# A change to a kernel

A Trainium2 kernel in Tile for eight cores. Each change is traced through the code before it is run; then its result is given, and at the end why.

## The reference

~~~python
import jax, jax.numpy as jnp
from jax import lax
import numpy as np
D_MODEL = 1024
BATCH = 1
SEQ = 256
DEPTH = 2
N_META = 16
D_MIX = D_MODEL
POOL_WIDTH = D_MIX // 4
POOL_WINDOWS = (2, 4, 8, 16)
POOL_GROUP = POOL_WIDTH // len(POOL_WINDOWS)
CONV_WIDTH = D_MIX // 4
CONV_K = 3
GLA_WIDTH = D_MIX // 2
GLA_HEADS = 4
GLA_DV = GLA_WIDTH // GLA_HEADS
GLA_DK = GLA_DV // 2
GLA_KW = GLA_HEADS * GLA_DK
GLA_GATE_RANK = 16
GLA_TAU = 16.0
GLA_CHUNK = 64
D_FF = 2816
FFN_RESID = 0.5
EPS = 1e-6
PROJ_SIZES = (POOL_WIDTH, CONV_WIDTH, CONV_WIDTH, CONV_WIDTH, GLA_KW, GLA_KW, GLA_WIDTH, GLA_GATE_RANK, GLA_WIDTH)
D_PROJ = sum(PROJ_SIZES)
kernel_name = 'hymba_pool_conv_gla_macaron_block'
def rms_norm(x, g):
    xf = x.astype(jnp.float32)
    y = xf * lax.rsqrt(jnp.mean(xf * xf, axis=-1, keepdims=True) + EPS)
    return (y * g.astype(jnp.float32)).astype(x.dtype)
def swiglu(h, w_gate, w_up, w_down):
    return (jax.nn.silu(h @ w_gate) * (h @ w_up)) @ w_down
def pool_mixer(p, w_group, scale):
    B, L, _ = p.shape
    pg = p.reshape(B, L, len(POOL_WINDOWS), POOL_GROUP).astype(jnp.float32)
    csum = jnp.cumsum(pg, axis=1)
    pos = jnp.arange(1, L + 1, dtype=jnp.float32)
    outs = []
    for i, w in enumerate(POOL_WINDOWS):
        ci = csum[:, :, i]
        prev = jnp.pad(ci, ((0, 0), (w, 0), (0, 0)))[:, :L]
        cnt = jnp.minimum(pos, float(w))[None, :, None]
        outs.append((ci - prev) / cnt - pg[:, :, i])
    m = jnp.stack(outs, axis=2).astype(p.dtype)
    y = jnp.einsum('blgc,gcd->blgd', m, w_group)
    return y.reshape(B, L, POOL_WIDTH) * scale
def conv_mixer(gate_b, gate_c, u, w_conv):
    z = gate_c * u
    y = lax.conv_general_dilated(
        z, w_conv[:, None, :].astype(z.dtype), window_strides=(1,),
        padding=[(CONV_K - 1, 0)], dimension_numbers=('NWC', 'WIO', 'NWC'),
        feature_group_count=CONV_WIDTH)
    return gate_b * y
def gla_mixer(q, k, v, g_low, out_gate, w_g2, b_g2, norm_g):
    B, L, _ = q.shape
    out_dtype = q.dtype
    f32 = jnp.float32
    log_a = jax.nn.log_sigmoid((g_low @ w_g2 + b_g2).astype(f32)) / GLA_TAU
    pad_front = (-N_META) % GLA_CHUNK
    Lp = L + pad_front
    n_chunks = Lp // GLA_CHUNK
    def to_chunks(t, d):
        t = jnp.pad(t.astype(f32), ((0, 0), (pad_front, 0), (0, 0)))
        t = t.reshape(B, n_chunks, GLA_CHUNK, GLA_HEADS, d)
        return t.transpose(1, 0, 3, 2, 4)
    qc = to_chunks(q, GLA_DK) * (GLA_DK ** -0.5)
    kc = to_chunks(k, GLA_DK)
    vc = to_chunks(v, GLA_DV)
    gc = to_chunks(log_a, GLA_DK)
    causal = jnp.tril(jnp.ones((GLA_CHUNK, GLA_CHUNK), dtype=bool))
    def step(S, inp):
        qi, ki, vi, gi = inp
        b = jnp.cumsum(gi, axis=2)
        inter = jnp.einsum('bhtd,bhde->bhte', qi * jnp.exp(b), S)
        diff = b[:, :, :, None, :] - b[:, :, None, :, :]
        decay = jnp.exp(jnp.where(causal[:, :, None], diff, -jnp.inf))
        scores = jnp.einsum('bhtd,bhsd,bhtsd->bhts', qi, ki, decay)
        intra = jnp.einsum('bhts,bhse->bhte', scores, vi)
        b_last = b[:, :, -1:, :]
        S = S * jnp.exp(b_last[:, :, 0, :])[..., None] + jnp.einsum(
            'bhsd,bhse->bhde', ki * jnp.exp(b_last - b), vi)
        return S, inter + intra
    S0 = jnp.zeros((B, GLA_HEADS, GLA_DK, GLA_DV), f32)
    _, o = lax.scan(step, S0, (qc, kc, vc, gc))
    o = o.transpose(1, 0, 3, 2, 4).reshape(B, Lp, GLA_HEADS, GLA_DV)[:, pad_front:]
    o = o * lax.rsqrt(jnp.mean(o * o, axis=-1, keepdims=True) + EPS)
    o = o * norm_g.reshape(GLA_HEADS, GLA_DV).astype(f32)
    o = o.reshape(B, L, GLA_WIDTH) * jax.nn.silu(out_gate.astype(f32))
    return o.astype(out_dtype)
def setup_float32(seed: int = 0) -> dict:
    key = jax.random.key(0)
    ks = jax.random.split(key, 22)
    f32 = jnp.float32
    nrm = lambda k, shape, s: jax.random.normal(k, shape, f32) * s
    gain = lambda k, shape: 1.0 + 0.02 * jax.random.normal(k, shape, f32)
    return {
        'x': nrm(ks[0], (BATCH, SEQ, D_MODEL), 1.0),
        'meta': nrm(ks[1], (N_META, D_MODEL), 1.0),
        'ffn1_pre': gain(ks[2], (DEPTH, D_MODEL)),
        'ffn1_post': gain(ks[3], (DEPTH, D_MODEL)),
        'ffn1_wg': nrm(ks[4], (DEPTH, D_MODEL, D_FF), D_MODEL ** -0.5),
        'ffn1_wu': nrm(ks[5], (DEPTH, D_MODEL, D_FF), D_MODEL ** -0.5),
        'ffn1_wd': nrm(ks[6], (DEPTH, D_FF, D_MODEL), D_FF ** -0.5),
        'mix_pre': gain(ks[7], (DEPTH, D_MODEL)),
        'mix_post': gain(ks[8], (DEPTH, D_MODEL)),
        'w_in': nrm(ks[9], (DEPTH, D_MODEL, D_PROJ), D_MODEL ** -0.5),
        'pool_w': nrm(ks[10], (DEPTH, len(POOL_WINDOWS), POOL_GROUP, POOL_GROUP), POOL_GROUP ** -0.5),
        'pool_scale': gain(ks[11], (DEPTH, POOL_WIDTH)),
        'conv_w': nrm(ks[12], (DEPTH, CONV_K, CONV_WIDTH), CONV_K ** -0.5),
        'gla_w2': nrm(ks[13], (DEPTH, GLA_GATE_RANK, GLA_KW), GLA_GATE_RANK ** -0.5),
        'gla_b2': nrm(ks[14], (DEPTH, GLA_KW), 0.01),
        'gla_norm': gain(ks[15], (DEPTH, GLA_WIDTH)),
        'w_out': nrm(ks[16], (DEPTH, D_MIX, D_MODEL), D_MIX ** -0.5),
        'ffn2_pre': gain(ks[17], (DEPTH, D_MODEL)),
        'ffn2_post': gain(ks[18], (DEPTH, D_MODEL)),
        'ffn2_wg': nrm(ks[19], (DEPTH, D_MODEL, D_FF), D_MODEL ** -0.5),
        'ffn2_wu': nrm(ks[20], (DEPTH, D_MODEL, D_FF), D_MODEL ** -0.5),
        'ffn2_wd': nrm(ks[21], (DEPTH, D_FF, D_MODEL), D_FF ** -0.5),
    }
def reference_float32(x, meta, ffn1_pre, ffn1_post, ffn1_wg, ffn1_wu, ffn1_wd,
              mix_pre, mix_post, w_in, pool_w, pool_scale, conv_w,
              gla_w2, gla_b2, gla_norm, w_out,
              ffn2_pre, ffn2_post, ffn2_wg, ffn2_wu, ffn2_wd):
    B = x.shape[0]
    h = jnp.concatenate(
        [jnp.broadcast_to(meta.astype(x.dtype)[None], (B, N_META, D_MODEL)), x], axis=1)
    split_idx = np.cumsum(PROJ_SIZES)[:-1].tolist()
    for l in range(DEPTH):
        f = swiglu(rms_norm(h, ffn1_pre[l]), ffn1_wg[l], ffn1_wu[l], ffn1_wd[l])
        h = h + FFN_RESID * rms_norm(f, ffn1_post[l])
        a = rms_norm(h, mix_pre[l])
        proj = a @ w_in[l]
        p_pool, c_b, c_c, c_u, g_q, g_k, g_v, g_low, g_out = jnp.split(proj, split_idx, axis=-1)
        y_pool = pool_mixer(p_pool, pool_w[l], pool_scale[l])
        y_conv = conv_mixer(c_b, c_c, c_u, conv_w[l])
        y_gla = gla_mixer(g_q, g_k, g_v, g_low, g_out, gla_w2[l], gla_b2[l], gla_norm[l])
        mix = jnp.concatenate([y_pool, y_conv, y_gla], axis=-1) @ w_out[l]
        h = h + rms_norm(mix, mix_post[l])
        f = swiglu(rms_norm(h, ffn2_pre[l]), ffn2_wg[l], ffn2_wu[l], ffn2_wd[l])
        h = h + FFN_RESID * rms_norm(f, ffn2_post[l])
    return h[:, N_META:]
_drawn_inputs = setup_float32
def setup_float32(seed=0):
    import zlib
    import numpy as np
    out = dict(_drawn_inputs(seed))
    spreads = {}
    factors = {'ffn1_post': 3.232,
     'mix_post': 2.691,
     'pool_scale': 12.181,
     'gla_b2': 8.0,
     'gla_norm': 13.593,
     'ffn2_pre': 4.072,
     'ffn2_post': 16.417}
    for name, (base, spread) in spreads.items():
        noise = np.random.default_rng([zlib.crc32(name.encode()), seed]).standard_normal(out[name].shape)
        drawn = base * np.exp(spread * noise) if base else spread * noise
        out[name] = __import__('jax').numpy.asarray(drawn.astype(out[name].dtype))
    for name, factor in factors.items():
        out[name] = (out[name] * factor).astype(out[name].dtype)
    return out
def setup_inputs():
    return {k: jnp.asarray(v).astype(jnp.bfloat16) for k, v in setup_float32(0).items()}
def reference(**inputs):
    out = reference_float32(**{k: v.astype(jnp.float32) for k, v in inputs.items()})
    return jax.tree.map(lambda v: v.astype(jnp.bfloat16), out)
~~~

## The kernel

This version passes the check below. Parts that the changes do not touch are left out, as marked.

~~~python
import bisect
import heapq
import ml_dtypes
import numpy as np
import concourse.bass as bass
from concourse import mybir
BF = mybir.dt.bfloat16
F32 = mybir.dt.float32
AF = mybir.ActivationFunctionType
OP = mybir.AluOpType
GROUPS = [list(range(8))]
EPS = 1e-6
D = 1024
T = 17
NH = 8 * T
C = 68
HID = 352
MT = [(0, 128), (128, 128), (256, 96)]
def input_shard_spec():
    c8 = ("core_a", "core_b", "hbm")
    c4 = ("core_a", "core_b")
    return {
        "ffn1_wg": (None, None, c8), "ffn1_wu": (None, None, c8), "ffn1_wd": (None, c8, None),
        "ffn2_wg": (None, None, c8), "ffn2_wu": (None, None, c8), "ffn2_wd": (None, c8, None),
        "pool_w": (None, c4, "hbm", None), "pool_scale": (None, c4),
        "conv_w": (None, None, c8), "gla_w2": (None, None, c4), "gla_b2": (None, c4),
        "gla_norm": (None, c8),
    }
class Sched:
    def __init__(self):
        self.ops, self.lw, self.rd, self.avail = [], {}, {}, {}
        self.alt = {}
    def op(self, eng, dur, fn, r=(), w=(), lat=0.13, early=0.0, fill=None, alt=None):
        eng = eng if isinstance(eng, tuple) else (eng,)
        i = len(self.ops)
        self.alt[i] = {e: (alt or {}).get(e, (dur, lat)) for e in eng}
        deps, t0 = set(), 0.0
        for k in r:
            if k in self.lw:
                deps.add(self.lw[k])
            if k not in self.lw:
                t0 = max(t0, self.avail.get(k, 0.0))
        for k in w:
            if k in self.lw:
                deps.add(self.lw[k])
            deps.update(self.rd.get(k, ()))
        deps.discard(i)
        for k in w:
            self.lw[k] = i
            self.rd[k] = []
        for k in r:
            self.rd.setdefault(k, []).append(i)
        self.nm = getattr(self, "nm", {})
        self.nm[i] = "_".join(str(x) for x in list(w)[0]) if w and isinstance(list(w)[0], tuple) else ""
        self.ops.append((eng, dur, fn, deps, lat, t0, early, fill))
    def place(self, prio):
        ops, succ = self.ops, self.succ
        n = len(ops)
        left = [len(o[3]) for o in ops]
        rdy = [o[5] for o in ops]
        heap = [(-prio[i], i) for i in range(n) if left[i] == 0]
        heapq.heapify(heap)
        busy = {}
        start, on = [0.0] * n, [None] * n
        end = 0.0
        while heap:
            _, i = heapq.heappop(heap)
            engs, alt = ops[i][0], self.alt[i]
            best = None
            for e in engs:
                iv = busy.setdefault(e, [(-1.0, self.free[e])] if e in self.free else [])
                t = rdy[i]
                k = bisect.bisect_right(iv, (t, 1e9))
                if k and iv[k - 1][1] > t:
                    t = iv[k - 1][1]
                while k < len(iv) and iv[k][0] < t + alt[e][0]:
                    t = iv[k][1]
                    k += 1
                if best is None or t + sum(alt[e]) < best[0] - 1e-9:
                    best = (t + sum(alt[e]), t, e, k)
            _, t, e, k = best
            dur, lat = alt[e]
            busy[e].insert(k, (t, t + dur))
            start[i], on[i] = t, e
            end = max(end, t + dur + lat)
            for j in succ[i]:
                left[j] -= 1
                rdy[j] = max(rdy[j], t + dur + lat)
                if left[j] == 0:
                    heapq.heappush(heap, (-prio[j], j))
        return end, start, on
    def run(self, tries=3000):
        ops = self.ops
        n = len(ops)
        self.succ = [[] for _ in range(n)]
        for i, o in enumerate(ops):
            for d in o[3]:
                self.succ[d].append(i)
        bl = [0.0] * n
        for i in range(n - 1, -1, -1):
            bl[i] = ops[i][1] + ops[i][4] + max([bl[j] for j in self.succ[i]], default=0.0)
        rng = np.random.RandomState(1)
        best, pr = self.place(bl), np.array(bl)
        for q in range(tries):
            c = pr.copy()
            k = rng.randint(1, 1 + (4, 16, 64)[q % 3])
            idx = rng.randint(0, n, k)
            c[idx] += rng.randn(k) * (0.5, 2.0, 6.0)[q // 3 % 3]
            r = self.place(c.tolist())
            if r[0] <= best[0]:
                best, pr = r, c
        self.end, start, on = best
        print("model end", self.end, "path", max(bl))
        for i in sorted(range(n), key=lambda i: start[i]):
            if ops[i][1] == 0.8:
                print("SEND", start[i], self.nm[i])
        order = sorted((start[i] - ops[i][6], start[i], i) for i in range(n))
        pe_t = 0.9
        for _, st, i in order:
            o = ops[i]
            if on[i] == "pe":
                if o[7] is not None and st - pe_t > 0.12:
                    o[7]((st - pe_t - 0.05) * (0.65 if st < 5 else 1))
                pe_t = st + o[1]
            o[2](on[i])
def kernel(tc, ins, outs):
    nc = tc.nc
    out = outs[0]
    pid_s = nc.sync.partition_id()
    V, S, G = nc.vector, nc.scalar, nc.gpsimd
    def bc(ap, n):
        return ap.unsqueeze(2).to_broadcast([ap.shape[0], ap.shape[1], n])
    sel_np = np.zeros((8, C, 2, 2 * T), np.float32)
    inv_np = np.zeros((8, 32, NH), np.float32)
    tap_np = np.zeros((8, 2, 32, 9), np.float32)
    for r in range(8):
        for j in range(2):
            for i in range(T):
                t = T * r + i - C * j
                if 0 <= t < C:
                    sel_np[r, t, j, i] = 1.0
        w = 2 << (r // 2)
        inv_np[r] = w / np.minimum(np.arange(NH) + 1, w)
        tap = np.where(np.arange(16) < w, 1.0 / w, 0.0)
        tap_np[r, 0, :, 8] = tap[0]
        tap_np[r, 1, :, 8] = tap[8]
        tap[0] -= 1.0
        tap_np[r, :, :, 0:8] = tap.reshape(2, 1, 8)
    sel_d = nc.inline_tensor(sel_np.astype(ml_dtypes.bfloat16), name="sel_tab")
    inv_d = nc.inline_tensor(inv_np, name="inv_tab")
    tap_d = nc.inline_tensor(tap_np, name="tap_tab")
    import contextlib
    with contextlib.ExitStack() as es:
        cst = es.enter_context(tc.sbuf_pool(name="cst", bufs=1))
        wts = es.enter_context(tc.sbuf_pool(name="wts", bufs=1))
        exb = es.enter_context(tc.sbuf_pool(name="exb", bufs=1))
        wk = es.enter_context(tc.sbuf_pool(name="wk", bufs=1))
        ps = es.enter_context(tc.psum_pool(name="ps", bufs=1))
        identf = cst.tile([128, 128], F32, name="identf")
        ident = cst.tile([128, 128], BF, name="ident")
        G.memset(identf[:], 1.0)
        G.affine_select(out=identf[:], in_=identf[:], compare_op=OP.is_equal, fill=0.0, base=0,
                        pattern=[[-1, 128]], channel_multiplier=1)
        mask = cst.tile([C, C], F32, name="mask")
        G.memset(mask[:], 1.0)
        G.affine_select(out=mask[:], in_=mask[:], compare_op=OP.is_ge, fill=0.0, base=0,
                        pattern=[[1, C]], channel_multiplier=-1)
        sd = Sched()
        A_, V_, P_, G_ = "act", "dve", "pe", "pool"
        last_pe = [None]
        gate_on = [False]
        class PEW:
            def __getattr__(self, n):
                f = getattr(nc.tensor, n)
                def g(*a, **k):
                    i = f(*a, **k)
                    last_pe[0] = i
                    return i
                return g
        PE = PEW()
        sync_dep = mybir.DependencyInfo(mybir.DependencyClass.Sync, mybir.DependencyReason.DATA)
        link = [2.4]
        def load(key, dur, q, out_, in_, r=(), gated=True):
            def fn(e):
                with nc.allow_non_contiguous_dma(reason="weight slices"):
                    d = q.dma_start(out=out_, in_=in_)
                if gated and last_pe[0] is not None:
                    tc.add_manual_dep(d.ins, last_pe[0].ins.name, sync_dep, reason="pace the weight stream")
            if not gated:
                fn(None)
                link[0] += dur
                for k in (key, ("ld", key)):
                    sd.avail[k] = link[0] + 0.2
                return
            r = list(r) + ([("ffn1", "wd", 0, 2)] if gated and q is nc.sync else [])
            sd.op(G_, max(dur, 0.4), fn, r, [key, ("ld", key)] + ([("ffn1", key[1], 0, key[3])] if key[0] == "ffn2" and key[2] == 1 else []), lat=1.5, early=3.0)
        xt = [cst.tile([C, D], BF, name=f"x{j}") for j in range(4)]
        gb = {}
        for n in ("ffn1_pre", "ffn1_post", "mix_pre", "mix_post", "ffn2_pre", "ffn2_post"):
            gb[n] = cst.tile([128, 2, 8], BF, name="gb_" + n)
        S.dma_start(out=gb["ffn1_pre"][:], in_=ins["ffn1_pre"][:, :].rearrange("l (p k) -> p l k", k=8))
        S.preload_act_table_set("natural_log_exp_and_others")
        nc.sync.dma_start(out=xt[0][16:C, :], in_=ins["x"][0, 0:C - 16, :])
        nc.sync.dma_start(out=xt[0][0:16, :], in_=ins["meta"][:, :])
        nc.sync.dma_start(out=xt[1][:], in_=ins["x"][0, C - 16:2 * C - 16, :])
        selb = cst.tile([C, 2, 2 * T], BF, name="selb")
        invc = cst.tile([64, NH], F32, name="invc")
        taps = cst.tile([128, 9], F32, name="taps")
        W = {}
        def load_gu(f, l, n, gated=True):
            t = W[f, n, l] = W["ffn1", n, 0] if (f, l) == ("ffn2", 1) else wts.tile([128, 8, HID], BF, name=f"{f}{n}{l}")
            src = ins[f"{f}_{n}"][l, :, :].rearrange("(p k) n -> p k n", k=8)
            nch = 4 if gated else 2
            for hq in range(nch):
                hf = hq * 2 // nch
                w_ = 8 // nch
                load((f, n, l, hf), 2.2 / nch, nc.sync, t[:, w_ * hq:w_ * hq + w_], src[:, w_ * hq:w_ * hq + w_],
                     r=[] if gated else [(f, "wg" if (n, hf) != ("wg", 0) else "-", l, 0 if (n, hf) == ("wg", 1) else 1)] +
                     ([(f, "wu", l, 0)] if (n, hf) == ("wu", 1) else []), gated=gated)
        def load_wd(f, l, gated=True):
            t = W[f, "wd", l] = W["ffn1", "wd", 0] if (f, l) == ("ffn2", 1) else wts.tile([128, 3, D], BF, name=f"{f}wd{l}")
            for m, (o, n) in enumerate(MT):
                load((f, "wd", l, m), 0.75, nc.sync, t[0:n, m, :], ins[f"{f}_wd"][l, o:o + n, :],
                     r=[] if gated else [("ld", ("x", 3))], gated=gated)
        def load_ffn(f, l):
            load_gu(f, l, "wg")
            load_gu(f, l, "wu")
            load_wd(f, l)
        def load_mix(l):
            t = W["win", l] = wts.tile([128, 8, 512], BF, name=f"win{l}")
            gl = W["wgl", l] = wts.tile([128, 8, 16], BF, name=f"wgl{l}")
            w2, sc, pw = (W.setdefault((n, l), small[n, l]) for n in ("w2", "scb", "pw"))
            wo = W["wo", l] = wts.tile([128, D], BF, name=f"wo{l}")
            wp = W["wp", l] = wts.tile([64, D], BF, name=f"wp{l}")
            src = ins["w_in"][l, :, :].rearrange("(p k) n -> p k n", k=8)
            hd = pid_s // 2
            par = pid_s % 2
            load(("wgl", l), 0.45, nc.sync, gl[:], src[:, :, 2048:2064])
            if l:
                load(("w2", l), 0.1, nc.sync, w2[:], ins["gla_w2"][l, :, :])
                load(("scb", l, 0), 0.1, nc.sync, sc[64:128, 0:1], ins["gla_b2"][l, :].unsqueeze(1))
                load(("scb", l, 1), 0.1, nc.sync, sc[0:64, 1:2], ins["gla_norm"][l, :].unsqueeze(1))
                load(("scb", l, 1), 0.1, nc.sync, sc[0:64, 2:3], ins["pool_scale"][l, :].unsqueeze(1))
                load(("scb", l, 2), 0.1, nc.sync, sc[0:32, 3:6], ins["conv_w"][l, :, :].rearrange("k c -> c k"))
                load(("pw", l), 0.1, nc.sync, pw[:], ins["pool_w"][l, 0, :, :])
            load(("wp", l), 0.4, nc.sync, wp[:], ins["w_out"][l, bass.ds(hd * 64, 64), :])
            segs = [
                (2, 256, 64, 2064 + pid_s * 64),
                (0, 0, 64, 1024 + hd * 64), (0, 64, 64, 1280 + hd * 64),
                (1, 128, 64, 1536 + pid_s * 64), (1, 192, 64, 1536 + hd * 128 + 64 - par * 64),
                (3, 384, 32, 512 + pid_s * 32), (3, 416, 32, 768 + pid_s * 32),
                (3, 448, 32, 256 + pid_s * 32), (3, 480, 32, pid_s * 32),
            ]
            for (m, o, n, c) in segs:
                for k in ((0, 4), (4, 8)) if n == 64 else ((0, 8),):
                    load(("win", l, m), 0.4 if n == 64 else 0.45, nc.sync, t[:, k[0]:k[1], o:o + n], src[:, k[0]:k[1], bass.ds(c, n)])
            load(("wo", l), 0.2, nc.sync, wo[0:64, :], ins["w_out"][l, bass.ds(512 + pid_s * 64, 64), :])
            load(("wo", l), 0.2, nc.sync, wo[64:96, :], ins["w_out"][l, bass.ds(256 + pid_s * 32, 32), :])
        load_gu("ffn1", 0, "wg", False)
        load("sel", 0.1, nc.sync, selb[:], sel_d[bass.ds(pid_s, 1), :, :, :].rearrange("o a b c -> (o a) b c"), r=[("ld", ("x", 3))], gated=False)
        load_gu("ffn1", 0, "wu", False)
        load(("x", 2), 0.4, nc.sync, xt[2][:], ins["x"][0, 2 * C - 16:3 * C - 16, :], r=[("ffn1", "wu", 0, 1)], gated=False)
        load(("x", 3), 0.4, nc.sync, xt[3][:], ins["x"][0, 3 * C - 16:4 * C - 16, :], r=[("ld", ("x", 2))], gated=False)
        load_wd("ffn1", 0, False)
        late = [("ffn1", "wd", 0, 2)]
        for i, n in enumerate(("ffn1_post", "mix_pre", "mix_post", "ffn2_pre", "ffn2_post")):
            G.dma_start(out=gb[n][:], in_=ins[n][:, :].rearrange("l (p k) -> p l k", k=8))
            sd.avail["gb", n] = 5.0 + 0.7 * i
        small = {}
        for l in range(2):
            sc = small["scb", l] = wts.tile([128, 8], BF, name=f"scb{l}")
            w2 = small["w2", l] = wts.tile([16, 64], BF, name=f"w2{l}")
            pw = small["pw", l] = wts.tile([32, 64], BF, name=f"pw{l}")
        with nc.allow_non_contiguous_dma(reason="small columns"):
            for i, (key, o_, i_) in enumerate([
                    (("w2", 0), small["w2", 0][:], ins["gla_w2"][0, :, :]),
                    (("pw", 0), small["pw", 0][:], ins["pool_w"][0, 0, :, :]),
                    (("scb", 0, 0), small["scb", 0][64:128, 0:1], ins["gla_b2"][0, :].unsqueeze(1)),
                    (("scb", 0, 1), small["scb", 0][0:64, 1:2], ins["gla_norm"][0, :].unsqueeze(1)),
                    (("scb", 0, 1), small["scb", 0][0:64, 2:3], ins["pool_scale"][0, :].unsqueeze(1)),
                    (("scb", 0, 2), small["scb", 0][0:32, 3:6], ins["conv_w"][0, :, :].rearrange("k c -> c k"))]):
                G.dma_start(out=o_, in_=i_)
                sd.avail[key] = 8.5 + 0.7 * i
        for g_ in range(2):
            load("taps", 0.1, nc.sync, taps[32 + 64 * g_:64 + 64 * g_, :], tap_d[bass.ds(pid_s, 1), g_, :, :].rearrange("o a b -> (o a) b"), r=late, gated=False)
        load("invc", 0.1, nc.sync, invc[32:64, :], inv_d[bass.ds(pid_s, 1), :, :].rearrange("o a b -> (o a) b"), r=late, gated=False)
        sd.free = {G_: link[0] + 0.3}
        load_mix(0)
        load_ffn("ffn2", 0)
        load_ffn("ffn1", 1)
        load_mix(1)
        V.tensor_copy(ident[:], identf[:])
        ones = cst.tile([128, 128], BF, name="ones")
        V.memset(ones[:], 1.0)
        onesf = cst.tile([128, NH], F32, name="onesf")
        V.memset(onesf[:], 1.0)
        epst = cst.tile([128, 1], F32, name="epst")
        V.memset(epst[:], EPS)
        epsr = {}
        for n in (D, 128):
            hi = float(np.float32(n * EPS).astype(ml_dtypes.bfloat16))
            for i, v in enumerate((hi, n * EPS - hi)):
                epsr[n, i] = cst.tile([1, NH], BF, name=f"epsr{n}{i}")
                V.memset(epsr[n, i][:], v)
        gain = gb
        wrm = cst.tile([128, 256], BF, name="wrm")
        V.memset(wrm[:], 1.0)
        n_sub = 6
        big = {h: exb.tile([128, 8 * D], BF, name=f"big{h}") for h in range(2)}
        fib = {h: big[h][0:T].rearrange("p (r d) -> p r d", d=D) for h in range(2)}
        def early(h, i):
            return big[h][:, 64 * T * i:64 * T * (i + 1)].rearrange("p (r f) -> p r f", f=8 * T)
        rsb, agb = {}, {}
        for s_ in range(n_sub):
            for h in range(2):
                rsb[s_, h] = early(h, 2 * s_) if s_ < 3 else exb.tile([128, 8, 8 * T], BF, name=f"rs{s_}{h}")[:]
                if s_ < n_sub - 1:
                    agb[s_, h] = early(h, 2 * s_ + 1) if s_ < 3 else exb.tile([128, 8, 8 * T], BF, name=f"ag{s_}{h}")[:]
        act0 = {h: exb.tile([128, 8, 8 * T], BF, name=f"a0{h}")[:] for h in range(2)}
        shared = [t[:] for t in big.values()] + [rsb[s_, h] for s_ in range(3, n_sub) for h in range(2)] + [agb[s_, h] for s_ in range(3, n_sub - 1) for h in range(2)]
        rgb = {(s_, h): exb.tile([128, 8, T], F32, name=f"rg{s_}{h}") for s_ in range(5) for h in range(2)}
        shared += [t[:] for t in rgb.values()]
        hres = {h: cst.tile([128, 8, T], F32, name=f"h{h}") for h in range(2)}
        gu = [ps.tile([128, 512], F32, name=f"gu{i}") for i in range(3)]
        dnb = [ps.tile([128, 512], F32, name=f"dn{i}") for i in range(3)]
        smb = ps.tile([128, 512], F32, name="smb")
        stb = ps.tile([128, 512], F32, name="stb")
        snd = {h: wk.tile([128, 8, 8, T], BF, name=f"snd{h}") for h in range(2)}
        hT = {h: wk.tile([128, 3, NH], BF, name=f"hT{h}") for h in range(2)}
        sg = {(h, m): wk.tile([128, NH], F32, name=f"sg{h}{m}") for h in range(2) for m in range(3)}
        sqt = {h: wk.tile([128, 8, T], BF, name=f"sq{h}") for h in range(2)}
        t1t = {h: wk.tile([128, 8, T], F32, name=f"t1{h}") for h in range(2)}
        abt = {h: wk.tile([128, 8, T], BF, name=f"ab{h}") for h in range(2)}
        rt = {h: wk.tile([128, T], F32, name=f"r{h}") for h in range(2)}
        ant = [wk.tile([64, D], BF, name=f"an{i}") for i in range(2)]
        ust = {(h, m): wk.tile([128, NH], F32, name=f"us{h}{m}") for h in range(2) for m in range(3)}
        gst = {(h, m): wk.tile([128, NH], F32, name=f"gs{h}{m}") for h in range(2) for m in range(3)}
        R0 = {h: wk.tile([128, NH], F32, name=f"R0{h}") for h in range(2)}
        dgt = [wk.tile([C, C], F32, name=f"dg{j}") for j in range(2)]
        t1g, hgp = ({h: wk.tile([128, 8, T], F32, name=f"{n}{h}") for h in range(2)} for n in ("t1g", "hgp"))
        junk = wk.tile([C, D], BF, name="junk")
        def act(out_, in_, func, n, r, w, **kw):
            ps_src = any(k in ("sm", "st") or k[0] in ("gu", "Gt", "U", "dn") for k in r)
            sd.op(A_, (0.07 if ps_src else 0.115) + n * 0.0007 + (0.09 if "bias" in kw else 0.0),
                  lambda e: S.activation(out_, in_, func, **kw), r, w, lat=0.15)
        def dve(n, r, w, fn):
            sd.op(V_, 0.07 + n * 0.00104, lambda e: fn(), r, w, lat=0.13)
        def tt(out_, a, b, o, n, r, w):
            dve(n, r, w, lambda: V.tensor_tensor(out=out_, in0=a, in1=b, op=o))
        def sb2(n, r, w, fn):
            sd.op((V_, "gp"), 0.07 + n * 0.00104, lambda e: fn(V if e == V_ else G), r, w, lat=0.13,
                  alt={"gp": (0.08 + n * 0.0025, 0.2)})
        def cp(out_, in_, n, r, w, eng=(A_, V_)):
            sd.op(eng, 0.08 + n * 0.0009, lambda e: S.copy(out_, in_) if e == A_ else V.tensor_copy(out_, in_), r, w)
        def mm(cols, n, r, w, fn, fill=None):
            sd.op(P_, n * (0.002 + cols * 0.0005), lambda e: fn(), r, w, lat=0.2, fill=fill)
        def warm(ap):
            def f(gap):
                for _ in range(int(gap / 0.075)):
                    PE.matmul(ap[:, 0:128], ones[:], wrm[:, 0:128], start=True, stop=True)
            return f
        def rstd(out_, src, n, cnt, r, w, half=False):
            act(out_, src, AF.Ln, n, r, w, scale=(4.0 if half else 1.0) / cnt)
            act(out_, out_, AF.Exp, n, w, w, scale=-0.5)
        def eps_mm(ap, cnt, n):
            for i in range(2):
                PE.matmul(ap, ones[0:1, 0:ap.shape[0]], epsr[cnt, i][0:1, 0:n], start=(i == 0), stop=False)
        with tc.collective(replica_groups=GROUPS, shared_outs=shared, sems=34) as cc:
            sem_i = [0]
            def next_sem():
                s_ = cc.sems[sem_i[0]]
                sem_i[0] += 1
                return s_
            def send(dst, src, r, w, dur=0.8, **kw):
                sem = next_sem()
                def fn(e):
                    inc = cc.remote_dma_broadcast_einops(dst, src, remote_sem=sem, **kw)
                    cc.wait_inc(sem, inc, acquire=[dst])
                sd.op(G_, dur, fn, r, w, lat=0.85)
            gi = [0]
            def next_gu():
                gi[0] += 1
                return gi[0] % 3
            def first_norm(h):
                for j in (2 * h, 2 * h + 1):
                    ss = wk.tile([C, 1], F32, name=f"ss0{j}")
# ... lines 387 to 395 left out
                    def tr(pt=pt, xv=xv):
                        for k in range(8):
                            PE.transpose(pt[:, k, :], xv[:, k, :], ident[:C, :C])
# ... lines 399 to 403 left out
                def fr():
                    for j in range(2):
                        PE.matmul(stb[:, C * j:C * j + C], onesf[0:C, 0:128], dgt[j][:], start=True, stop=True)
                mm(300, 2, [("dg", 0), ("dg", 1)], ["st"], fr)
                cp(R0[h][:], stb[:, 0:NH], NH, ["st"], [("R", 0, h, 0), ("R", 0, h, 1)], A_)
            def first_res(h):
                ph = smb[:, 0:8 * T].rearrange("p (k t) -> p k t", t=T)
                def f():
                    for k in range(8):
                        for jj in range(2):
                            xv = xt[2 * h + jj][:].rearrange("t (p k) -> t k p", k=8)
                            PE.matmul(ph[:, k, :], xv[:, k, :], selb[:, jj, 0:T], start=(jj == 0), stop=(jj == 1))
                mm(128, 16, [("x", 2 * h), ("x", 2 * h + 1), "sel"], ["sm"], f)
                cp(hres[h][:], ph, 8 * T, ["sm"], [("h", h)], V_)
                next_hgp(0, h)
            def scatter(s, h, banks):
                for i, (b, ks) in enumerate(banks):
                    pd = dnb[b][:, 0:3 * NH].rearrange("p (k n) -> p k n", n=NH)
                    o = snd[h][:, :, ks[0]:ks[-1] + 1, :].rearrange("p r k t -> p k r t")
                    i_ = pd[:, 0:len(ks), :].rearrange("p k (r t) -> p k r t", t=T)
                    cp(o, i_, len(ks) * NH, [("dn", b)], [("snd", h, b)])
                send(rsb[s, h], snd[h][:].rearrange("p r k t -> p r (k t)"), [("snd", h, b) for b in range(3)],
                     [("rs", s, h)], rearrange="R p S f -> S p R f")
            KS = ((0, 1, 2), (3, 4, 5), (6, 7))
            def finish(s, h, post, l, pre, lp):
# ... lines 429 to 432 left out
                def f():
                    for q in range(8):
                        PE.matmul(pff, ident[:], rsb[s, h][:, q], start=(q == 0), stop=(q == 7))
# ... lines 436 to 441 left out
                def stats():
                    eps_mm(stb[:, 0:T], D, T)
                    for k in range(8):
                        PE.matmul(stb[:, 0:T], ones[:], sq[:, k, :], start=False, stop=(k == 7))
# ... lines 446 to 462 left out
                        def tr(pt=pt, q=q):
                            for k in range(4):
                                PE.transpose(pt[:, k, :], ab[:, 4 * q + k, :], ident[:])
# ... lines 466 to 468 left out
                    def wr(e):
                        if h == 0:
                            nc.sync.dma_start(out=out[0, 0:1, :], in_=fib[0][16:17, 0, :])
                            nc.sync.dma_start(out=out[0, 1:120, :].rearrange("(r i) d -> i r d", i=T), in_=fib[0][:, 1:8, :])
                        else:
                            nc.sync.dma_start(out=out[0, 120:256, :].rearrange("(r i) d -> i r d", i=T), in_=fib[1])
# ... lines 475 to 478 left out
                rr = wk.tile([128, T], F32, name=f"rr{s}{h}")
# ... lines 480 to 483 left out
            def gains(o_, i_, pre, lp, h, r, w):
                sb2(8 * T, r + [("gb", pre)], w, lambda E: E.tensor_tensor(
                    out=o_[:], in0=i_[:], in1=bc(gain[pre][:, lp, :], T), op=OP.mult))
            PRE = (("mix_pre", 0), ("ffn2_pre", 0), ("ffn1_pre", 1), ("mix_pre", 1), ("ffn2_pre", 1))
            def next_hgp(s, h):
                if s < 5:
                    gains(hgp[h], hres[h], *PRE[s], h, [("h", h)], [("hgp", h)])
            def rhs_of(src):
                v = src.rearrange("p r (k t) -> p k r t", t=T)
                return lambda k: v[:, k]
            def split(ap):
                return ap.rearrange("p (r t) -> p r t", t=T)
            def ffn(s, h, src, keys, f, l, first=False):
                rhs = rhs_of(src)
                bs = [next_gu() for _ in MT]
                place = [(i // 2, i % 2) for i in range(6)]
                pg = [gu[bs[b]][:, NH * i:NH * i + NH] for b, i in place]
                def g_or_u(q, w):
                    m, b = q % 3, place[q][0]
                    o, n = MT[m]
                    def f_():
                        for k in range(8):
                            PE.matmul(split(pg[q][:n]), W[f, w, l][:, k, o:o + n], rhs(k), start=(k == 0), stop=(k == 7))
                    mm(NH, 8, keys + [(f, w, l, 0), (f, w, l, 1)], [("gu", bs[b])], f_, None if q % 2 else warm(gu[bs[b]][:, 0:256]))
# ... lines 508 to 511 left out
                def silu(m):
# ... lines 513 to 515 left out
                    ek, uk, gk = ("sg", h, m), ("us", h, m), ("gs", h, m)
                    tt(g_, pg[m][:n], Rv[:n], OP.mult, NH, [("gu", bs[place[m][0]])] + Rk, [gk])
                    act(e_, g_, AF.Exp, NH, [gk], [ek], scale=-1.0)
                    dve(NH // 2, [ek], [ek], lambda: V.tensor_scalar(out=e_, in0=e_, scalar1=1e18, scalar2=1.0, op0=OP.min, op1=OP.add))
                    act(e_, e_, AF.Ln, NH, [ek], [ek])
                    act(e_, e_, AF.Exp, NH, [ek], [ek], scale=-1.0)
                    tt(u_, pg[3 + m][:n], Rv[:n], OP.mult, NH, [("gu", bs[place[3 + m][0]])] + Rk, [uk])
                    sb2(NH, [uk, gk], [uk], lambda E: E.tensor_tensor(out=u_, in0=u_, in1=g_, op=OP.mult))
                    tt(hT[h][:n, m, :], e_, u_, OP.mult, NH, [ek, uk], [("hT", h, m)])
# ... lines 525 to 529 left out
                for m, (_, n) in enumerate(MT):
                    for b, ks in enumerate(KS):
                        def f_(m=m, n=n, b=b, ks=ks):
                            for i, k in enumerate(ks):
                                PE.matmul(dnb[b][:, i * NH:i * NH + NH], wdv[:n, m, k, :], hT[h][:n, m, :],
                                          start=(m == 0 and i == 0), stop=(m == 2 and i == len(ks) - 1))
                        mm(NH, len(ks), [("hT", h, m), (f, "wd", l, m)], [("dn", b)], f_, None if m else warm(dnb[b][:, 0:256]))
                scatter(s, h, list(enumerate(KS)))
            def prep_mix(l):
                sc = cst.tile([128, 8], F32, name=f"sc{l}")
# ... lines 540 to 555 left out
                def f1():
                    for k in range(8):
                        PE.transpose(gT[:, k, :], W["wgl", l][:, k, :], ident[:])
# ... lines 559 to 562 left out
                def f2():
                    for k in range(8):
                        PE.matmul(pl[:, k, :], gTs[:, k, :], W["w2", l][:], start=True, stop=True)
# ... lines 566 to 577 left out
            dgw = wk.tile([128, 9, 64], BF, name="dgw")
            V.memset(dgw[:], 0.0)
            mst = {}
            def mix_state(l):
                if l:
                    mst[l] = mst[0]
                    return
                mst[l] = dict(
                    b=cst.tile([128, 2 * NH], F32, name=f"b{l}"),
                    kb=cst.tile([64, 4, C], BF, name=f"kb{l}"),
                    vt=cst.tile([C, 4, 128], BF, name=f"vt{l}"),
                    zp=cst.tile([128, 24 + 2 * NH], BF, name=f"zp{l}"),
                )
                V.memset(mst[l]["zp"][:], 0.0)
            mxt = {}
            def mtile(h, name, shape, dt):
                if (h, name) not in mxt:
                    mxt[h, name] = wk.tile(shape, dt, name=f"m_{name}{h}")
                return mxt[h, name]
            def mixer(s, h, src, keys, l):
# ... lines 598 to 601 left out
                def proj(m, extra=[]):
                    b = next_gu()
                    p = gu[b][:, 0:NH]
                    def f():
                        for k in range(8):
                            PE.matmul(split(p), win[:, k, 128 * m:128 * m + 128], rhs(k), start=(k == 0), stop=(k == 7))
                    mm(NH, 8, keys + [("win", l, m)] + extra, [("gu", b)], f, warm(gu[b][:, 0:256]))
                    return p, ("gu", b)
                def K(n):
                    return ("m", h, n)
# ... lines 612 to 614 left out
                def scaled(p, pk, name, dt=F32):
                    o_ = mtile(h, name, [128, NH], dt)
                    tt(o_[:], p, Rv, OP.mult, NH, [pk] + Rk, [K(name)])
                    return o_, K(name)
# ... lines 619 to 653 left out
                J = 2 * h + 1
                dif = mtile(h, "dif", [128, 2, J], F32)
                F = mtile(h, "F", [64, 2, J], F32)
# ... lines 657 to 672 left out
                def fv():
                    for c in range(2):
                        PE.transpose(pvt[:, c, :], vT[:, C * c:C * c + C], ident[:])
# ... lines 676 to 685 left out
                    def f(c=c, ci=ci, psc=psc):
                        for j in range(ci + 1):
                            PE.matmul(psc[:, j, :], kx[c][:, j, :] if j < ci else kb[:, ci, :], qs[:, C * c:C * c + C], start=True, stop=True)
# ... lines 689 to 693 left out
                    def f(c=c, ci=ci, sct=sct):
                        for j in range(ci + 1):
                            PE.matmul(po[:, C * c:C * c + C], st_["vt"][:, j, :], sct[:, j, :], start=(j == 0), stop=(j == ci))
# ... lines 697 to 706 left out
                    def ft(j0=j0):
                        for j in range(j0, j0 + 4):
                            PE.matmul(pw_, dgw[:, 8 if (j == 0 and h == 0) else j, :], zp[:, 16 + t0 - j:16 + t0 - j + NH],
                                      start=(j == 0), stop=(j == 7))
# ... lines 711 to 723 left out
                def hst():
                    eps_mm(pst, 128, NH)
                    PE.matmul(pst, ones[:, 0:64], osq[:], start=False, stop=True)
# ... lines 727 to 731 left out
                for b_, ks in enumerate(KS):
                    def f(b_=b_, ks=ks):
                        for i, k in enumerate(ks):
                            PE.matmul(dnb[b_][:, i * NH:i * NH + NH], wov[:, k, :], mT[:], start=True, stop=True)
                    mm(NH, len(ks), [K("mT0"), K("mT1"), K("mT2"), ("wop", l, 0), ("wop", l, 1), ("wo", l)], [("dn", b_)], f, warm(dnb[b_][:, 0:256]))
                scatter(s, h, list(enumerate(KS)))
            sd.avail[("x", 0)] = 2.7
# ... lines 739 to 744 left out
            def src_of(s, h):
                if s == 0:
                    return act0[h], [("a0", h, q) for q in range(2)]
                return agb[s - 1, h], [("ag", s - 1, h)]
# ... lines 749 to 775 left out
            E_ = mybir.EngineType
# ... lines 777 to 779 left out
~~~

## The check

Each version is built for the chip and then run in the instruction-level simulator with its race detector on. The run must end, and the outputs must be finite and agree with the reference within bounds. A version can fail by a data race, a semaphore race, a deadlock, NaN or inf, wrong values, a read of memory that it has not written, or a refusal by the build. The simulator fills memory that was never written with NaN and refuses most reads of bytes that still belong to an earlier tile. Tile gives a tile its slot at its first write; tiles of one tag take their slots in the order in which the code first writes them, while other ready work may be reordered; a deadlock over slots is found when the kernel is built.

## Change 1, to the kernel above

~~~diff
--- before.py
+++ after.py
@@ -26,6 +26,50 @@
         "conv_w": (None, None, c8), "gla_w2": (None, None, c4), "gla_b2": (None, c4),
         "gla_norm": (None, c8),
     }
+PRIO = [
+    785, 711, 549, 485, 811, 598, 862, 736, 636, 591, 420, 651, 507, 692, 661, 841, 419, 698, 358, 830, 404, 381,
+    520, 323, 436, 265, 383, 277, 445, 236, 567, 264, 615, 480, 539, 317, 513, 350, 217, 190, 285, 530, 212, 408,
+    314, 118, 220, 263, 179, 627, 139, 454, 178, 226, 134, 204, 343, 199, 237, 144, 361, 688, 352, 434, 924, 832,
+    907, 878, 884, 922, 845, 919, 901, 923, 849, 914, 898, 838, 865, 904, 779, 742, 773, 727, 837, 896, 899, 902,
+    797, 926, 730, 825, 856, 912, 823, 913, 876, 908, 893, 847, 905, 892, 928, 911, 921, 771, 895, 836, 916, 835,
+    866, 915, 792, 853, 764, 744, 818, 725, 867, 740, 774, 662, 685, 891, 806, 894, 870, 608, 702, 781, 900, 616,
+    658, 881, 927, 890, 883, 879, 882, 502, 469, 320, 568, 560, 597, 757, 364, 368, 796, 814, 670, 739, 589, 650,
+    613, 594, 789, 731, 614, 699, 863, 521, 565, 626, 554, 575, 703, 808, 663, 794, 821, 724, 855, 786, 472, 657,
+    563, 726, 505, 488, 802, 758, 801, 719, 714, 571, 576, 780, 646, 679, 498, 630, 450, 732, 815, 471, 713, 620,
+    687, 795, 667, 761, 778, 553, 745, 696, 644, 776, 903, 691, 529, 600, 501, 483, 684, 782, 585, 557, 421, 531,
+    517, 523, 648, 669, 586, 609, 690, 741, 643, 791, 708, 813, 920, 382, 770, 386, 790, 819, 384, 75, 106, 224,
+    71, 800, 496, 117, 141, 68, 158, 338, 857, 751, 423, 569, 861, 678, 874, 716, 409, 637, 407, 604, 877, 439,
+    676, 528, 689, 515, 784, 887, 497, 398, 652, 433, 546, 525, 400, 720, 387, 635, 709, 733, 510, 705, 494, 704,
+    759, 700, 715, 918, 592, 717, 805, 612, 897, 803, 917, 629, 812, 839, 752, 541, 555, 649, 462, 477, 737, 772,
+    827, 783, 634, 334, 809, 601, 581, 373, 542, 850, 552, 342, 284, 315, 822, 743, 765, 718, 760, 449, 348, 707,
+    495, 475, 422, 304, 631, 305, 653, 602, 354, 666, 748, 889, 484, 828, 858, 440, 834, 674, 340, 481, 273, 307,
+    345, 319, 656, 411, 607, 448, 579, 639, 697, 677, 925, 665, 367, 873, 749, 729, 596, 468, 721, 869, 583, 514,
+    379, 606, 347, 487, 410, 872, 297, 910, 346, 473, 769, 798, 394, 326, 262, 561, 527, 339, 599, 491, 489, 290,
+    452, 807, 247, 595, 388, 245, 313, 611, 309, 267, 641, 712, 365, 722, 269, 683, 603, 266, 754, 466, 675, 362,
+    829, 509, 333, 886, 888, 846, 544, 564, 906, 799, 826, 508, 701, 395, 909, 860, 787, 885, 788, 706, 392, 755,
+    681, 391, 443, 335, 298, 499, 372, 287, 578, 229, 254, 437, 201, 413, 259, 300, 230, 193, 550, 380, 187, 302,
+    363, 371, 370, 694, 250, 180, 214, 854, 406, 493, 582, 506, 456, 817, 332, 543, 777, 375, 444, 747, 446, 242,
+    225, 235, 213, 276, 680, 241, 655, 775, 268, 211, 538, 198, 207, 638, 349, 753, 476, 632, 682, 840, 215, 227,
+    526, 195, 447, 196, 246, 492, 278, 194, 559, 403, 723, 852, 756, 511, 429, 633, 261, 306, 426, 766, 244, 186,
+    202, 824, 185, 551, 177, 176, 389, 293, 524, 848, 210, 218, 580, 130, 767, 577, 762, 377, 292, 280, 673, 672,
+    188, 842, 376, 256, 562, 360, 328, 415, 654, 181, 344, 288, 463, 617, 299, 233, 249, 172, 303, 274, 174, 593,
+    728, 435, 272, 880, 390, 427, 864, 219, 624, 316, 393, 430, 458, 535, 504, 533, 318, 206, 301, 503, 168, 164,
+    331, 166, 479, 289, 470, 156, 671, 486, 98, 482, 418, 464, 222, 171, 275, 248, 401, 695, 457, 163, 175, 322,
+    451, 159, 283, 453, 622, 366, 228, 152, 537, 359, 556, 252, 143, 243, 161, 136, 490, 142, 478, 431, 145, 138,
+    474, 693, 337, 132, 574, 640, 610, 625, 351, 441, 251, 416, 558, 793, 169, 203, 191, 312, 588, 162, 232, 125,
+    93, 184, 605, 61, 378, 536, 428, 425, 135, 140, 353, 208, 357, 114, 628, 647, 189, 216, 414, 295, 396, 153,
+    279, 455, 131, 167, 238, 329, 534, 522, 122, 234, 260, 128, 160, 205, 570, 107, 133, 584, 405, 738, 735, 572,
+    810, 566, 833, 843, 645, 397, 871, 548, 291, 374, 619, 155, 120, 182, 518, 532, 467, 157, 197, 102, 369, 97,
+    146, 385, 321, 87, 103, 519, 516, 271, 150, 111, 72, 112, 399, 461, 355, 621, 330, 95, 281, 209, 89, 255, 81,
+    356, 101, 90, 116, 327, 424, 154, 412, 587, 324, 545, 325, 286, 465, 86, 239, 119, 308, 336, 402, 253, 768,
+    151, 659, 820, 341, 750, 257, 500, 173, 831, 442, 547, 432, 573, 734, 804, 664, 816, 844, 851, 460, 642, 868,
+    590, 746, 763, 859, 686, 438, 192, 710, 165, 618, 296, 875, 129, 623, 74, 294, 258, 36, 512, 282, 94, 46, 660,
+    84, 311, 63, 58, 200, 85, 240, 123, 540, 77, 99, 310, 54, 82, 170, 59, 183, 70, 147, 100, 137, 110, 221, 73,
+    66, 44, 80, 148, 109, 126, 83, 52, 60, 105, 62, 127, 459, 22, 223, 108, 115, 76, 15, 1, 18, 53, 91, 23, 7, 19,
+    42, 3, 41, 417, 27, 51, 50, 124, 45, 33, 30, 270, 121, 69, 149, 88, 38, 231, 32, 43, 24, 668, 92, 49, 79, 65,
+    67, 64, 57, 31, 12, 113, 25, 14, 6, 40, 26, 21, 56, 2, 4, 0, 104, 37, 55, 39, 48, 10, 5, 8, 9, 13, 47, 96, 16,
+    29, 35, 11, 28, 34, 20, 17, 78,
+]
 class Sched:
     def __init__(self):
         self.ops, self.lw, self.rd, self.avail = [], {}, {}, {}
@@ -99,22 +143,16 @@
         bl = [0.0] * n
         for i in range(n - 1, -1, -1):
             bl[i] = ops[i][1] + ops[i][4] + max([bl[j] for j in self.succ[i]], default=0.0)
-        rng = np.random.RandomState(1)
-        best, pr = self.place(bl), np.array(bl)
-        for q in range(tries):
-            c = pr.copy()
-            k = rng.randint(1, 1 + (4, 16, 64)[q % 3])
-            idx = rng.randint(0, n, k)
-            c[idx] += rng.randn(k) * (0.5, 2.0, 6.0)[q // 3 % 3]
-            r = self.place(c.tolist())
-            if r[0] <= best[0]:
-                best, pr = r, c
+        best = self.place(PRIO if len(PRIO) == n else bl)
         self.end, start, on = best
         print("model end", self.end, "path", max(bl))
         for i in sorted(range(n), key=lambda i: start[i]):
             if ops[i][1] == 0.8:
                 print("SEND", start[i], self.nm[i])
-        order = sorted((start[i] - ops[i][6], start[i], i) for i in range(n))
+        at = [0.0] * n
+        for i in range(n):
+            at[i] = max([start[i] - ops[i][6]] + [at[d] + 1e-6 for d in ops[i][3]])
+        order = sorted((at[i], start[i], i) for i in range(n))
         pe_t = 0.9
         for _, st, i in order:
             o = ops[i]
~~~

### Trace

1. The hunks, in order.
 - Hunk 1 adds a module-level list `PRIO` of integers. It names no buffer, bank, semaphore, tag, shape or index.
 - Hunk 2a, in `Sched.run`, removes the `RandomState(1)` search of 3000 tries and calls `self.place(PRIO if len(PRIO) == n else bl)` once. It can alter `start` and `on`, that is, the order in which all ops are issued and which engine takes an op that has a choice.
 - Hunk 2b replaces the sort key `start[i] - ops[i][6]` by `at[i]`, which is raised above `at[d]` for each dependency `d`. It can touch the issue place of any op with `early` set, and so the weight tiles and the manual PE dependency in `load`.

2. Python legality of hunk 2a. `place` returns `end, start, on`; the old `best` was the same triple, and `self.end, start, on = best` still fits. `pr`, `rng`, `c`, `idx` have no later use in `run`. `tries` stays an unused argument. `bl` is still built, and `max(bl)` is still printed. `place` reads `self.succ`, built just above, and `self.free`, set by `sd.free = {G_: link[0] + 0.3}` before the ops of the late loads. This closes without a remainder.

3. Question: can a bad length or bad content of `PRIO` give an illegal order? If `len(PRIO)` differs from n, `bl` is used, which was the starting point of the old search. If it equals n, each entry is only a heap key: `heap = [(-prio[i], i) for i in range(n) if left[i] == 0]`, and an op is pushed only when `left[j] == 0`. Walk: on the first trip only ops without dependencies are in the heap; on a middle trip, popping i lowers `left[j]` of its successors and sets `rdy[j] = max(rdy[j], t + dur + lat)`; on the last trip the heap empties after all n ops, because dependencies always point to earlier indices and so hold no cycle. Every op gets a `start` at or after the end of all its dependencies. Priority values therefore choose among topological orders only. The exact n cannot be formed, since op-creating lines are left out (in ffn, finish, first_norm, mixer, prep_mix and the closing loop over `l`), but both branches are legal.

4. Hunk 2b by hand. The loop `for i in range(n)` reads `at[d]` for `d` in `ops[i][3]`. `op` collects `deps` from `self.lw` and `self.rd`, which hold only indices already appended, and `deps.discard(i)` drops the op itself. So d < i and `at[d]` is final when read. First trip: op 0 has no deps and `at[0] = start[0] - early`. A middle trip with an ordinary op, early 0, say start 20.0 and a dependency that started at 19.0 with dur 0.2 and lat 0.13: `at[d]` is at most 19.0, so `at[i]` is 20.0. By induction `at[i] <= start[i]` as every op has dur plus lat above 1e-6. Ordinary ops keep their start as key.

5. The loads: `early=3.0`. Take a load with start 40.0 whose last reader of the old bytes started at 39.0. The old key was 37.0, ahead of the reader at 39.0; the new key is 39.000001. This matters where bytes are reused: `W["ffn1", n, 0] if (f, l) == ("ffn2", 1)` shares a tile, and the load lists `("ffn1", key[1], 0, key[3])` in `w`, so its deps include the matmuls that read `(f, w, l, 0)` and `(f, w, l, 1)`. The load is now issued after those reads in every schedule, and Tile's write-after-read tracking sees reader, then writer. The new key is stricter than the old one. A load without a dependency still goes out 3 µs ahead, which precedes nothing it must follow. The call of the layer-1 `ffn2` load is in an omitted line.

6. Is there a cycle through `tc.add_manual_dep(d.ins, last_pe[0].ins.name, ...)`? `last_pe[0]` is the latest PE instruction already issued when `fn` runs. The edge points backward in issue order, and Tile's data edges point backward too. A moved load only takes a later PE instruction as pace. No cycle arises.

7. Does a new order break semaphores of the sends? `sem = next_sem()` runs in `send`, at construction, so each transfer keeps its own index whatever the issue order. In `fn` the broadcast and `cc.wait_inc(sem, inc, acquire=[dst])` stay together, with one semaphore per transfer. `PRIO` is a constant and the old seed was fixed too, so the eight cores run one program in one order; each core issues its broadcast before its own wait. A wait held by one core cannot be for a send that another core issues behind a wait in a different order. The count is unchanged against `sems=34`.

8. Can remote data arrive over bytes still being read under a new schedule? `big[h]` holds `rs`/`ag` for stages 0 to 2 and, as `fib[h]`, the last gather. A core sends its stage-5 result only after all cores have scattered stage 5, and each scatter hangs by data on that core's reads of stages 0 to 2 of the same h. That order comes from data, not from priorities. The remaining receive buffers in `rsb`, `agb`, `rgb` and `act0` have a name per stage and half.

9. Warm-up matmuls. `o[7]` is called just before `o[2]` with a gap taken from the new starts. In the printed calls `warm` writes 128 columns of a `gu` or `dn` bank. The op it precedes writes that same key, so previous readers and writers of the bank are in its deps and already issued. For `dn`, it is only given at `m == 0`, whose first matmul has start True; for `proj` the group restarts at `k == 0`. In `ffn`, `None if q % 2 else warm(...)` puts it on q 0, 2, 4, the first half of each bank under `i // 2`, and the write-after-write dep on `("gu", bs[b])` keeps construction order among these. The calling order of `g_or_u` is in omitted lines, but it does not depend on the schedule. PSUM clearing stays right: the Trainium skill states that a flagged first matmul clears the bits of its bank, not the data, so a finished neighbour group keeps its sums.

10. Engine choice. Ops via `sb2` may move to GpSimd, which has no PSUM route according to the Trainium skill. The printed ones read `hres`, `gb`, `ust`, `gst`, all SBUF. `cp` chooses only ACT or DVE, both able to read PSUM. Omitted calls cannot be checked; the old search already let them fall on either engine.

11. Space and slots: no tile is added, and each printed tile has a name of its own in pools with `bufs=1`, `mtile` caching its own. A changed order of first writes does not contest a slot among them.

12. Weighing. A route to a fault left open is a key missing from some op's `r` or `w` in an omitted line, which a new order could expose as wrong values. No printed line shows one. The riskiest access is the reload of the `ffn1` layer-0 weight tiles for `ffn2` layer 1, and it is closed by `at[i] = max([start[i] - ops[i][6]] + [at[d] + 1e-6 for d in ops[i][3]])`. The forecast is that the version passes.

Verdict before the run: it passes the check (chance of passing: 88 in 100).

### Result

The version passed the check.

## Why change 1 passed

A near version gave wrong values:

~~~text
AssertionError: relative error 7.852975e-01 > 2e-2
assert 0.785297483767888 < 0.02
~~~

From that version to this one:

~~~diff
--- before.py
+++ after.py
@@ -150,5 +150,8 @@
             if ops[i][1] == 0.8:
                 print("SEND", start[i], self.nm[i])
-        order = sorted((start[i] - ops[i][6], start[i], i) for i in range(n))
+        at = [0.0] * n
+        for i in range(n):
+            at[i] = max([start[i] - ops[i][6]] + [at[d] + 1e-6 for d in ops[i][3]])
+        order = sorted((at[i], start[i], i) for i in range(n))
         pe_t = 0.9
         for _, st, i in order:
~~~

Passing turns on the order in which `o[2](on[i])` is called. Tile derives its dependencies from the instructions as they are issued, so an op issued too early is ordered in the wrong direction.

`place` keeps each op after its dependencies, whatever `PRIO` holds. The sort could still undo that: a `load` has `early=3.0`, and the old key `start[i] - ops[i][6]` moved it 3 µs forward without looking at its dependencies. This matters where bytes are reused, as in `W["ffn1", n, 0] if (f, l) == ("ffn2", 1)` and the same sharing in `load_wd`. If the last matmul on the old weights starts less than 3 µs before the load, the load is issued first. Tile then makes that matmul wait for the new weights: finite, ordered and wrong.

The near version has `PRIO` with the old key and stopped at `relative error 7.852975e-01 > 2e-2`. The message names no pair; the ffn1 weight tiles are the only bytes that a printed `load` writes a second time, so their reload is the likely one. Only the key differs, and `[at[d] + 1e-6 for d in ops[i][3]]` keeps every load after its dependencies.

The starting kernel has the old key too. No printed line protected it there; likely its searched schedule left enough time between the last read and the reload. The rule comes from the code and Tile's dependency tracking.

On a chip. No chip run of this version is shown, and a pass in the simulator leaves that open.

The trace in hindsight. The forecast was right. Step 5 decided it: a reader at 39.0 and a load at 40.0 give an old key of 37.0 and a new one of 39.000001, and the near run shows the old key does harm in that version. Step 9 is false in "For `dn`, it is only given at `m == 0`": `mixer` also passes `warm(dnb[b_][:, 0:256])` for each of its three banks, with no such condition. This is harmless, since each matmul there has `start=True`. Step 7 is false in treating `cc.wait_inc` as a wait that a core holds: called as here it only announces the count, and this core's later reads and writes of `dst` wait for it. Step 8 is false in counting `act0` among the receive buffers: it is not in `shared`, no printed send writes it, and its name carries only the half. Neither slip changes the forecast. Steps 8, 9 and 10 rested partly on left-out lines: the declared reads in `finish`, the call order of `g_or_u` and the unseen `sb2` calls. The pass settles step 12's doubt about a missing key for this schedule only. Whether `len(PRIO)` equals n remains unshown.

To carry over. When a kernel's own scheduler sorts ops for issue by a time with a lead subtracted, check that the sort key still puts each op after its dependencies, above all loads into reused tiles; a new priority list can expose a key that passed by spacing alone.
